# A change to a kernel

A Trainium2 kernel in raw Bass. Each change is traced through the code before it is run; then its result is given, and at the end why.

## The inputs

From the reference program:

~~~python
D_MODEL = 1024
BATCH = 1
SEQ = 1024
DEPTH = 2
CHUNK = 64
N_MIXERS = 2
EPS = 1e-6
A_HEADS = 16
A_HEAD_DIM = 64
A_Q_RANK = 256
A_KV_RANK = 128
IDX_HEADS = 8
IDX_DIM = 64
TOPK_MAX = 256
Q_BLOCK = 128
A_PROJ = A_Q_RANK + A_KV_RANK + IDX_DIM + IDX_HEADS
B_HEAD = 64
B_HEADS = D_MODEL // B_HEAD
DECAY_RANK = 64
AAA_RANK = 64
GATE_RANK = 128
GN_EPS = 64e-5
D_FF = 2816
CONV_W = 3
N_A = (DEPTH + 1) // 2
N_B = DEPTH // 2
kernel_name = 'hybrid_dsa_rwkv7_convffn_adaln'
_drawn_inputs = setup_inputs
def setup_inputs(seed: int = 0) -> dict:
    key = jax.random.key(seed)
    ks = iter(jax.random.split(key, 48))
    f32 = jnp.float32
    D = D_MODEL
    H, dh, C = A_HEADS, A_HEAD_DIM, A_KV_RANK
    def nrm(shape, scale):
        return jax.random.normal(next(ks), shape, f32) * scale
    def gain(shape):
        return 1.0 + nrm(shape, 0.05)
    return {
        'x': nrm((BATCH, SEQ, D), 1.0),
        'c': nrm((BATCH, D), 1.0),
        'ada_w': nrm((DEPTH, D, 6 * D), 0.5 * D ** -0.5),
        'ada_b': nrm((DEPTH, 6 * D), 0.02),
        'norm_mix': gain((DEPTH, D)),
        'norm_ffn': gain((DEPTH, D)),
        'norm_final': gain((D,)),
        'a_w_in': nrm((N_A, D, A_PROJ), D ** -0.5),
        'a_q_norm': gain((N_A, A_Q_RANK)),
        'a_kv_norm': gain((N_A, C)),
        'a_kidx_g': gain((N_A, IDX_DIM)),
        'a_kidx_b': nrm((N_A, IDX_DIM), 0.02),
        'a_w_uq': nrm((N_A, A_Q_RANK, H * dh), A_Q_RANK ** -0.5),
        'a_w_qi': nrm((N_A, A_Q_RANK, IDX_HEADS * IDX_DIM), A_Q_RANK ** -0.5),
        'a_w_uk': nrm((N_A, H, C, dh), C ** -0.5),
        'a_w_uv': nrm((N_A, H, C, dh), C ** -0.5),
        'a_w_o': nrm((N_A, H * dh, D), (H * dh) ** -0.5),
        'b_mu': jax.random.uniform(next(ks), (N_B, 6, D), f32),
        'b_w_r': nrm((N_B, D, D), D ** -0.5),
        'b_w_k': nrm((N_B, D, D), D ** -0.5),
        'b_w_v': nrm((N_B, D, D), D ** -0.5),
        'b_w_o': nrm((N_B, D, D), D ** -0.5),
        'b_w0': nrm((N_B, D), 0.5),
        'b_w1': nrm((N_B, D, DECAY_RANK), D ** -0.5),
        'b_w2': nrm((N_B, DECAY_RANK, D), 0.5 * DECAY_RANK ** -0.5),
        'b_a0': nrm((N_B, D), 0.1),
        'b_a1': nrm((N_B, D, AAA_RANK), D ** -0.5),
        'b_a2': nrm((N_B, AAA_RANK, D), 0.5 * AAA_RANK ** -0.5),
        'b_g1': nrm((N_B, D, GATE_RANK), D ** -0.5),
        'b_g2': nrm((N_B, GATE_RANK, D), GATE_RANK ** -0.5),
        'b_k_k': 0.85 + nrm((N_B, D), 0.05),
        'b_k_a': gain((N_B, D)),
        'b_r_k': nrm((N_B, B_HEADS, B_HEAD), 0.1),
        'b_gn_g': gain((N_B, D)),
        'b_gn_b': nrm((N_B, D), 0.02),
        'f_w_up': nrm((DEPTH, D, 2 * D_FF), D ** -0.5),
        'f_conv_w': nrm((DEPTH, CONV_W, 2 * D_FF), 0.6),
        'f_conv_b': nrm((DEPTH, 2 * D_FF), 0.02),
        'f_w_down': nrm((DEPTH, D_FF, D), D_FF ** -0.5),
    }
def setup_inputs(seed=0):
    import zlib
    import numpy as np
    out = dict(_drawn_inputs(seed))
    spreads = {}
    factors = {'a_q_norm': 2.908,
     'a_kv_norm': 6.264,
     'a_kidx_b': 5.265,
     'b_w1': 4.368,
     'b_w2': 4.084,
     'b_a0': 5.909,
     'b_k_k': 200.0,
     'b_k_a': 5.175,
     'b_gn_g': 27.645,
     'b_gn_b': 38.073,
     'f_conv_b': 6.689,
     'norm_ffn': 4.375}
    for name, (base, spread) in spreads.items():
        noise = np.random.default_rng([zlib.crc32(name.encode()), seed]).standard_normal(out[name].shape)
        drawn = base * np.exp(spread * noise) if base else spread * noise
        out[name] = __import__('jax').numpy.asarray(drawn.astype(out[name].dtype))
    for name, factor in factors.items():
        out[name] = (out[name] * factor).astype(out[name].dtype)
    return out
~~~

## The kernel

This version passes the check below. Parts that the changes do not touch are left out, as marked.

~~~python
from collections import namedtuple
from contextlib import ExitStack
import concourse.bass as bass
from concourse import mybir
F32 = mybir.dt.float32
F32R = mybir.dt.float32r
U8 = mybir.dt.uint8
I32 = mybir.dt.int32
I16 = mybir.dt.int16
BF16 = mybir.dt.bfloat16
ACT = mybir.ActivationFunctionType
ALU = mybir.AluOpType
AX_X = mybir.AxisListType.X
P = 128
S = 1024
D = 1024
KT = D // P
TT = S // P
HALF = 512
NH = S // HALF
PAIRS = KT
CHUNK = 64
# ... lines 23 to 46 left out
def param_columns():
    col, at, rows = {}, 0, []
# ... lines 49 to 59 left out
def alloc(k, stack):
    nc = k.nc
    k.sb = lambda name, shape, dt=F32: stack.enter_context(nc.sbuf_tensor(name, shape, dt))
    k.sem = lambda name: stack.enter_context(nc.semaphore(name))
# ... lines 64 to 70 left out
    k.ps = [stack.enter_context(nc.psum_tensor(f"ps{i}", [P, S], F32)) for i in range(4)]
    k.w_raw = [k.sb(f"w_raw{i}", [P, KT, P]) for i in range(2)]
    k.w_hi = [k.sb(f"w_hi{i}", [P, KT, P], F32R) for i in range(2)]
    k.w_lo = [k.sb(f"w_lo{i}", [P, KT, P], F32R) for i in range(2)]
    k.w_mu = k.sb("w_mu", [P, KT // 2, P])
# ... lines 76 to 79 left out
    k.w_used = k.sem("w_used")
    k.stage_done = k.sem("stage_done")
    k.stages = 0
    k.blocks = k.hi_extra = 0
    k.landed = [0, 0]
    k.parts = {"pe": [], "act": [], "dve": [], "pool": [], "sp": []}
    k.norms = k.norm_lo = k.norm_hi = k.norm_acc = k.norm_t = 0
    k.nm = {n: k.sem("nm_" + n) for n in
            ("scale", "sq", "acc", "sum", "ms", "root", "rinv", "bcast", "t", "hi", "lo")}
def mod_col(layer, which, t=0):
    return layer * 48 + which * KT + t
def stage_end(k):
    k.stages += 1
    n = 3 * k.stages
    for name in ("pe", "act", "dve"):
        def barrier(eng, n=n):
            eng.drain().then_inc(k.stage_done, 1)
            eng.wait_ge(k.stage_done, n)
        k.parts[name].append(barrier)
    return n
def passes3(pe, out, w_hi, w_lo, x_hi, x_lo, first, last):
    pe.matmul(out, w_hi, x_hi, start=first, stop=False)
    pe.matmul(out, w_hi, x_lo, start=False, stop=False)
    return pe.matmul(out, w_lo, x_hi, start=False, stop=last)
def split_block(k, pool, s, kts, b, hi0):
    for n, tiles in enumerate((slice(0, kts // 2), slice(kts // 2, kts))):
        raw, hi = k.w_raw[s][:, tiles, :], k.w_hi[s][:, tiles, :]
        one = k.ones[:, 0:1].unsqueeze(2).to_broadcast([P, kts // 2, P])
        pool.tensor_tensor(hi, raw, one, ALU.mult).then_inc(k.w_hi_done, 1)
# ... lines 109 to 115 stand in the diff
            if extra:
                extra(sp, i, n)
            sp.wait_ge(k.w_split, i * count + (b0 + n + 1))
            sp.dma_start(k.w_raw[n % 2][:, 0:kts, :], source(i)).then_inc(k.w_landed[n % 2], 16)
# ... lines 120 to 125 stand in the diff
    def sp_part(sp):
        if trips is None:
            load(sp, 0)
        else:
            with sp.Fori(0, trips) as i:
                load(sp, i)
    def pool_part(pool):
        if trips is None:
            split(pool, 0)
        else:
            with pool.Fori(0, trips) as i:
                split(pool, i)
    k.parts["sp"].append(sp_part)
    k.parts["pool"].append(pool_part)
    total = count * (trips or 1)
    k.blocks += total
    for s in range(2):
        k.landed[s] += 8 * total
    return b0
def stream_weights(k, count, source):
    return stream_loop(k, count // 2, [(lambda i, s=s: source(i, s), KT) for s in range(2)])
def stream_pieces(k, blocks):
    b0, landed, hi0 = k.blocks, list(k.landed), k.hi_extra
    waits = []
    for n, pieces in enumerate(blocks):
        landed[n % 2] += 16 * len(pieces)
        waits.append(landed[n % 2])
    def sp_part(sp):
        for n, pieces in enumerate(blocks):
            sp.wait_ge(k.w_split, b0 + n + 1)
            for c0, c1, src in pieces:
                sp.dma_start(k.w_raw[n % 2][:, :, c0:c1], src).then_inc(k.w_landed[n % 2], 16)
    def pool_part(pool):
        for n in range(len(blocks)):
            pool.wait_ge(k.w_landed[n % 2], waits[n])
            pool.wait_ge(k.w_used, b0 + n + 1)
# ... lines 162 to 167 left out
def block_done(k, eng, b):
    eng.wait_ge(k.w_used, b + 3)
def wait_split(k, pe, b, kt=None, kts=KT):
    if kt == 0:
        pe.wait_ge(k.w_half, b + 1)
    elif kt is None or kt == kts // 2:
        pe.wait_ge(k.w_split, b + 3)
def setup_stage(k, a):
# ... lines 176 to 178 left out
    def sem(name):
        owned.append(sems.enter_context(nc.semaphore(name)))
        return owned[-1]
    with ExitStack() as st:
        sb = lambda name, shape, dt=F32: st.enter_context(nc.sbuf_tensor(name, shape, dt))
# ... lines 184 to 187 left out
        nsq = [sb(f"nsq{i}", [P, S]) for i in range(2)]
# ... lines 189 to 237 left out
    def pe_part(pe):
        pe.sem_inc(k.w_used, 2)
# ... lines 240 to 242 left out
        for i, (at, rows) in enumerate(PTILES):
# ... lines 244 to 257 left out
        for kt in range(KT):
# ... lines 259 to 265 left out
    def act_part(act):
        n = 0
        for i, tile in enumerate(PARAM_ROWS):
            at = 0
            for name, rows in tile:
# ... lines 271 to 274 left out
                elif name.startswith("kidx"):
                    src = a.a_kidx_g if name == "kidx_g" else a.a_kidx_b
# ... lines 277 to 291 left out
        for kt in range(KT):
# ... lines 293 to 297 left out
        for i, (at, rows) in enumerate(PTILES):
# ... lines 299 to 372 left out
def norm_stage(k, gain, layer=None, which=None, hi=None, lo=None, plain=None, keep=None, t=None):
# ... lines 374 to 382 left out
    halves = 1 if modulated else 2
# ... lines 384 to 410 left out
    def dve_part(dve):
# ... lines 412 to 428 left out
        for half in range(halves):
            cols = slice(half * (S // halves), (half + 1) * (S // halves))
# ... lines 431 to 447 left out
def ffn_stage(k, a, layer):
# ... lines 449 to 454 left out
        sb = lambda name, shape, dt=F32: st.enter_context(nc.sbuf_tensor(f"{name}_{layer}", shape, dt))
# ... lines 456 to 465 left out
        before = 3 * k.stages
# ... lines 467 to 482 left out
    UPS = 2 * FF_TILES
# ... lines 484 to 517 left out
    b0 = stream_loop(k, None, [(lambda i, n=n: up_block(0, 0, n), KT) for n in range(UPS)], first_loads)
# ... lines 519 to 529 left out
    def pe_up(pe, T, O, b, first=False, mod=None):
        if first:
# ... lines 532 to 534 left out
            for kt in range(KT):
                pe.wait_ge(k.nm["lo"], norm0 + kt + 1)
                for n in range(2):
                    wait_split(k, pe, b + n, kt)
                    for half in range(NH):
                        cols = slice(half * HALF, (half + 1) * HALF)
# ... lines 541 to 544 left out
        for n in range(2 if first else 0, UPS):
# ... lines 546 to 553 left out
            for kt in range(KT):
                wait_split(k, pe, b + n, kt)
                for half in range(NH):
                    cols = slice(half * HALF, (half + 1) * HALF)
                    last = passes3(pe, k.ps[n][:, cols], k.w_hi[n % 2][:, kt, :], k.w_lo[n % 2][:, kt, :],
                                   hn_hi[:, kt, cols], hn_lo[:, kt, cols], kt == 0, kt == KT - 1)
            last.then_inc(k.w_used, 1)
    def pe_down(pe, T, O, b, q, T_up=None):
        for m in range(KT):
# ... lines 563 to 568 left out
            for kt in range(FF_TILES):
                wait_split(k, pe, b + m, kt, FF_TILES)
                for half in range(NH):
                    cols = slice(half * HALF, (half + 1) * HALF)
# ... lines 573 to 575 left out
            last.then_inc(k.w_used, 1)
# ... lines 577 to 586 left out
        pe_up(pe, tiles0, outs0, b0, first=True)
# ... lines 588 to 594 left out
    def act_up(act, i, q, T, b, slot):
        col = lambda base, s: k.pc[:, bass.ds(i * (2 * FF_TILES) + (q * FF_TILES + s + base), 1)]
        for s in range(FF_TILES):
            for wi in range(2):
                block_done(k, act, b + (2 * s + wi))
                act.wait_ge(f["g_free"], T + (s + 1))
                act.activation(u[wi][:, 2:S + 2], k.ps[2 * s + wi][:, :], ACT.Copy).then_inc(f["u_copy"], 1)
# ... lines 602 to 606 left out
            act.activation(g_hi[:, slot * FF_TILES + s, :], c[1][:, :], ACT.Copy).then_inc(f["g_hi"], 1)
    def dve_up(dve, i, q, T, slot, between=None):
        for s in range(FF_TILES):
# ... lines 610 to 622 left out
            dve.tensor_tensor(g_lo[:, slot * FF_TILES + s, :], c[1][:, :],
                              g_hi[:, slot * FF_TILES + s, :].bitcast(F32), ALU.subtract).then_inc(f["g_free"], 1)
            if s == 0 and between:
                between()
    def dve_down(dve, b, last=False):
# ... lines 628 to 650 left out
    def dve_part(dve):
        dve.wait_ge(k.nm["lo"], norm0 + KT)
# ... lines 653 to 657 left out
        with dve.Fori(0, PARTS // 2) as i:
            for q in range(2):
                def between():
                    if q == 0:
                        dve_mod(dve, i, 1)
                    else:
                        dve_mod_end(dve, i)
                        dve_mod(dve, i + 1, 0)
                dve_up(dve, i, q + 1, i * (2 * FF_TILES) + (tiles0 + (q + 1) * FF_TILES), 1 - q,
                       between if layer == 0 else None)
# ... lines 668 to 670 left out
        dve_down(dve, b2, last=True)
# ... lines 672 to 675 left out
    stage_end(k)
def split_tiles(k, name, src, hi, lo, landed=None):
    hi_done, lo_done = k.sem(name + "_hi_done"), k.sem(name + "_lo_done")
    def act_part(act):
        for kt in range(KT):
            if landed:
                act.wait_ge(landed[kt], 16)
            act.activation(hi[:, kt, :], src[:, kt, :], ACT.Copy).then_inc(hi_done, 1)
    def dve_part(dve):
        for kt in range(KT):
            dve.wait_ge(hi_done, kt + 1)
            dve.tensor_tensor(lo[:, kt, :], src[:, kt, :], hi[:, kt, :].bitcast(F32), ALU.subtract
                              ).then_inc(lo_done, 1)
# ... lines 689 to 706 stand in the diff
                                   x_hi[:, kt, cols], x_lo[:, kt, cols], kt == 0, kt == KT - 1)
            last.then_inc(k.w_used, 1)
        front.pe_end(pe)
    def dve_part(dve):
        for m in range(KT):
            block_done(k, dve, b0 + m)
            gate = gate_col + m
            dve.scalar_tensor_tensor(out=k.h[:, m, :], in0=k.ps[m % 3][:, :], scalar=k.mod[:, gate:gate + 1],
                                     in1=k.h[:, m, :], op0=ALU.mult, op1=ALU.add).then_inc(resid, 1)
            front.dve(dve, m)
    def act_part(act):
        for m in range(KT):
            act.wait_ge(resid, m + 1)
            front.act(act, m)
# ... lines 721 to 726 stand in the diff
    sb = lambda st, name, shape, dt=F32: st.enter_context(nc.sbuf_tensor("d_" + name, shape, dt))
    before = 3 * k.stages
    spill = nc.dram_tensor("dsa_h", (KT, P, S), F32, kind="Internal").ap()
    kidx = sb(perm, "kidx", [P, S])
    lat = sb(perm, "lat", [P, 3 * S])
# ... lines 732 to 765 left out
    b0 = stream_pieces(k, [[(0, P, w_in[:, :, 0:P])], [(0, P, w_in[:, :, P:2 * P])],
# ... lines 767 to 783 left out
    sem = {n: sems.enter_context(nc.semaphore("d_" + n)) for n in (
        "w_landed", "spilled", "kidx_low",
        "m_acc", "m_ps", "m_done",
        "evac", "cmat", "wi_ps", "wi_done", "cent_ps", "cent", "sq", "sum", "ms", "root", "rinv", "bcast", "kidx", "lat",
        "scale", "iota", "edge", "near",
        "qi_ps", "qi_sb", "pre_ps", "pre_sb",
# ... lines 790 to 798 left out
    def hs(h):
        return slice(64 * h, 64 * h + 64)
    def bank(i):
        return k.ps[i // 2][:, (i % 2) * HALF:(i % 2 + 1) * HALF]
    def dist_of(s, c0=0, c1=None):
        at = s * (s + 1) // 2 * P
# ... lines 805 to 808 left out
    BITS = 32
    SIGNED = (5, 6)
    COMMON = 20
# ... lines 812 to 826 left out
    def sp_part(sp):
        sp.wait_ge(k.stage_done, before)
        for dst, src in ((w_uq, a.a_w_uq[0].rearrange("(t p) n -> p t n", p=P)),
# ... lines 830 to 832 left out
            sp.dma_start(dst, src).then_inc(sem["w_landed"], 16)
        for kt in range(KT):
# ... lines 835 to 837 left out
        for kt in range(KT):
# ... lines 839 to 842 left out
        for kt in range(KT):
# ... lines 844 to 851 left out
    def pe_prep(pe):
        def block(m, kt):
            wait_split(k, pe, b0 + m, kt)
            for n in range(NH):
                cols = slice(n * HALF, (n + 1) * HALF)
# ... lines 857 to 860 left out
        for kt in range(KT):
# ... lines 862 to 869 left out
        for n in range(NH):
            cols = slice(n * HALF, (n + 1) * HALF)
# ... lines 872 to 953 left out
    def blocks(A):
# ... lines 955 to 1036 left out
        last.then_inc(sem["y_ps"], 1)
    def pe_attention(pe):
# ... lines 1039 to 1056 left out
        for o in range(3 * PAIRS):
# ... lines 1058 to 1062 left out
            for c in range(NH):
                cols = slice(c * HALF, (c + 1) * HALF)
# ... lines 1065 to 1117 left out
    def act_attention(act):
# ... lines 1119 to 1133 left out
        for o in range(3 * PAIRS):
            m, src = o % PAIRS, k.ps[2 + o % 2]
# ... lines 1136 to 1166 left out
                        act.wait_ge(sem["y_ps"], A - 1)
# ... lines 1168 to 1171 left out
                act.wait_ge(sem["y_ps"], A)
# ... lines 1173 to 1203 left out
    def settle(dve, i, r):
        own, signed, first, last = SEARCHES[i]
        cols = slice(own[0] - 2, own[-1] - 1)
# ... lines 1207 to 1209 left out
        if signed is not None:
# ... lines 1211 to 1214 left out
            cols = slice(min(cols.start, one.start), max(cols.stop, one.stop))
# ... lines 1216 to 1275 left out
    SECOND, ALONE, LAST = 2 * PAIRS + 1, 2 * PAIRS + 1 + COMMON, 6 * PAIRS
# ... lines 1277 to 1282 left out
    def rounds_alone(A):
        if ALONE <= A < LAST - 4:
            at = lambda n: COMMON + (BITS - COMMON) * (n - ALONE) // (LAST - 4 - ALONE)
            return 2, range(at(A), at(A + 1))
        if LAST - 1 <= A < LAST + 6:
            at = lambda n: COMMON + (BITS - COMMON) * (n - LAST + 1) // 7
# ... lines 1289 to 1369 left out
                pool.wait_ge(sem["y_ps"], 8)
# ... lines 1371 to 1385 left out
def late_mods(k, a, room, nsq, w0, ready, x, x_hi, x_lo):
# ... lines 1387 to 1393 left out
    b0 = stream_loop(k, None, [(lambda i, m=m: w_o[:, :, m * P:(m + 1) * P], KT) for m in range(KT)])
# ... lines 1395 to 1397 left out
        w, kt = w0 + n // KT, n % KT
# ... lines 1399 to 1415 left out
    def pe_part(pe):
        for m in range(KT):
            if m >= 3:
                pe.wait_ge(resid, m - 2)
            for kt in range(KT):
# ... lines 1421 to 1423 left out
                for n in range(NH):
                    cols = slice(n * HALF, (n + 1) * HALF)
# ... lines 1426 to 1432 left out
        w, kt = n // KT, n % KT
# ... lines 1434 to 1458 left out
    x_ready = split_tiles(k, "d_o", x, x_hi, x_lo)
# ... lines 1460 to 1464 left out
def rwkv_project(k, a, scr, pool_const, pieces):
    nc = k.nc
    st = ExitStack()
    sb = lambda name, shape, dt=F32: st.enter_context(nc.sbuf_tensor("rp_" + name, shape, dt))
    sem = {n: k.sem("rp_" + n) for n in ("const", "t", "x", "hi", "lo", "hid", "w2", "half", "free", "sec", "ev")}
    RING = 4
    stored = [k.sem(f"rp_stored{i}") for i in range(2)]
    before = 3 * k.stages
    hn = sb("hn", [P, KT, S + 1])
    x_hi, x_lo = sb("x_hi", [P, KT, S + 1], F32R), sb("x_lo", [P, KT, S + 1], F32R)
# ... lines 1475 to 1486 left out
    b0, landed0, hi_done0 = k.blocks, list(k.landed), 2 * k.blocks + k.hi_extra
# ... lines 1488 to 1495 left out
    def halves(n):
        return slice(n * (KT // 2), (n + 1) * (KT // 2))
# ... lines 1498 to 1520 left out
    def scaled_pool(pool, j, n):
        kts, at = halves(n), hi_done0 + 5 * (2 * j + n)
        cur, prev = k.w_raw[j][:, kts, :], k.w_mu[:, :, :]
        hi = [k.w_hi[s][:, kts, :] for s in range(2)]
        lo = [k.w_lo[s][:, kts, :] for s in range(2)]
# ... lines 1526 to 1548 left out
    def split_pool(pool, j, n):
        kts = halves(n)
        one = k.ones[:, 0:1].unsqueeze(2).to_broadcast([P, KT // 2, P])
        for s in range(2):
            raw, hi = k.w_raw[s][:, kts, :], k.w_hi[s][:, kts, :]
# ... lines 1554 to 1574 left out
            act.wait_ge(sem["lo"], n - 2)
# ... lines 1576 to 1578 left out
        i, kt = n // KT, n % KT
# ... lines 1580 to 1583 left out
        act.activation(x_hi[:, n % KT, 1:S + 1], x[n % 3][:, :], ACT.Copy).then_inc(sem["hi"], 1)
    def mix_act(act, i):
        for kt in range(KT):
# ... lines 1587 to 1590 left out
        for kt in range(2):
# ... lines 1592 to 1600 left out
        for kt in range(KT):
            n = KT * i + kt
            dve.wait_ge(sem["hi"], n + 1)
            dve.tensor_tensor(x_lo[:, kt, 1:S + 1], x[n % 3][:, :], x_hi[:, kt, 1:S + 1].bitcast(F32), ALU.subtract
                              ).then_inc(sem["lo"], 1)
# ... lines 1606 to 1608 left out
        for kt in range(KT):
# ... lines 1610 to 1629 left out
    def second_pe(pe, o):
# ... lines 1631 to 1635 left out
        if o < KT:
            for n in range(NH):
                cols = slice(n * HALF, (n + 1) * HALF)
# ... lines 1639 to 1642 left out
        else:
            for h in range(2):
                m = 2 * (o - KT) + h
                for n in range(NH):
                    cols = slice(n * HALF, (n + 1) * HALF)
# ... lines 1648 to 1651 left out
    def pair_pe(pe, j):
        i, last_of = (j - R0) // (KT // 2), (j - R0) % (KT // 2) == KT // 2 - 1
        for kt in range(KT):
# ... lines 1655 to 1660 left out
                pe.wait_ge(sem["lo"], KT * i + kt + 1)
# ... lines 1662 to 1664 left out
            for s in range(2):
# ... lines 1666 to 1669 left out
                for n in range(NH):
                    cols = slice(n * HALF, (n + 1) * HALF)
# ... lines 1672 to 1686 left out
    def store(act, n, row, m, done, count):
        act.wait_ge(done, count)
        act.dma_start(scr[row, m, :, :], stage[n % RING][:, :]).then_inc(stored[n // 2 % 2], 16)
# ... lines 1690 to 1693 left out
    def second_act(act, o, n):
# ... lines 1695 to 1702 left out
        for h in range(2):
            row, m = ((W_, A_)[h], o) if o < KT else (G_, 2 * (o - KT) + h)
            store(act, n + h, row, m, sem["ev"], n + h + 1)
    def pair_act(act, j, n):
        act.wait_ge(k.w_used, b0 + 2 * j + 4)
        row, i = (R_, K_, V_)[(j - R0) // (KT // 2)], (j - R0) % (KT // 2)
        for s in range(2):
            act.activation(slot_act(act, n + s), k.ps[bank_pair(j)[s]][:, :], ACT.Copy).then_inc(sem["ev"], 1)
        for s in range(2):
            store(act, n + s, row, 2 * i + s, sem["ev"], n + s + 1)
    def act_part(act):
        act.wait_ge(sem["const"], 4)
        act.wait_ge(k.nm["hi"], hn_done)
        act.wait_ge(k.nm["lo"], lo0 + KT)
        ahead_act(act, 0)
        act.wait_ge(k.w_used, b0 + 4)
        act.activation(wa_h[0:64, :], k.ps[0][0:64, :], ACT.Tanh).then_inc(sem["hid"], 1)
        act.activation(wa_h[64:P, :], k.ps[0][64:P, :], ACT.Copy).then_inc(sem["hid"], 1)
        for kt in range(KT):
            if kt == KT - 1:
                act.wait_ge(k.w_used, b0 + 6)
# ... lines 1724 to 1756 left out
def rwkv_stage(k, a):
    nc = k.nc
    scr = nc.dram_tensor("rwkv_scratch", (6, PAIRS, P, S), F32, kind="Internal").ap()
    yscr = nc.dram_tensor("rwkv_y", (PAIRS, P, S), F32, kind="Internal").ap()
    st = consts = ExitStack()
    sb = lambda name, shape, dt=F32: st.enter_context(nc.sbuf_tensor("rc_" + name, shape, dt))
    C64 = CHUNK
# ... lines 1764 to 1773 left out
    def hs(h):
        return slice(64 * h, 64 * h + 64)
    consts_done = [0]
    CONST_PIECES = 9
    def pool_const(pool, piece):
# ... lines 1779 to 1787 left out
        def level(lv, part):
# ... lines 1789 to 1793 left out
            lo = part * half
# ... lines 1795 to 1802 left out
        elif piece == 3:
# ... lines 1804 to 1808 left out
            for h in range(2):
                done(pool.memset(heads2[hs(h), h:h + 1], 1.0))
                done(pool.memset(same[hs(h), hs(h)], 1.0))
            done(pool.memset(carry[:, :], 1.0))
            done(pool.memset(carry[:, :].rearrange("p (c t) -> p c t", t=CHUNK)[:, :, 0:1], 0.0))
        elif piece == 4:
            for part in range(2):
                level(0, 1 - part)
                for c in range(2):
                    done(pool.tensor_copy(first[hs(c), part, :], mask[hs(c), hs(c)]))
            level(1, 1)
            for c in range(2):
                done(pool.tensor_copy(first[hs(c), 2, :], mask[hs(c), hs(c)]))
        elif piece < CONST_PIECES:
            level(piece - 3, 1)
            for c in range(2):
                done(pool.tensor_copy(block[hs(c), piece - 5, :], mask[hs(c), hs(c)]))
# ... lines 1826 to 1828 left out
    before = 3 * k.stages
    st = ExitStack()
    BLK = S // P
    LV = range(1, 6)
    STEPS = 2 * BLK
    UPD = STEPS - 2
    T_A, T_B, T_K, G_M, G_BR, G_KA, G_KR = range(7)
# ... lines 1836 to 1866 stand in the diff
    y_lo = st.enter_context(nc.sbuf_tensor("rc_y_lo", [P, KT, S], F32R))
    nsq = st.enter_context(nc.sbuf_tensor("rc_nsq", [P, 3, S], F32))
    st.close()
    def bank(i):
        return k.ps[i // 2][:, (i % 2) * HALF:(i % 2 + 1) * HALF]
    def two(i):
        return k.ps[i][:, :].rearrange("p (b c) -> p b c", b=2)
    def at(x):
        return slice(x * C64, (x + 1) * C64)
    sem = {n: k.sem("rc_" + n) for n in (
        "k_ld", "w_ld", "a_ld", "r_ld", "v_ld", "g_ld", "gn_ld", "store", "omka",
        "sq", "km1", "na", "km", "scan", "cump", "exp", "pend", "sum", "max", "rs", "kk",
        "ar1", "kt", "rk", "b", "ar0", "bt", "bon_ps", "bon", "bv",
        "t_ps", "t_sb", "g2_ps", "g2_sb", "g3_ps", "g3_sb", "id_sb", "tb_ps", "tb_sb", "ks_ps", "ks_sb",
        "s0_ps", "sx", "s_ps", "s_sb", "q_ps", "q_sb", "y_ps", "y_sb",
        "s1", "yc", "ysq", "vrs", "gn", "z", "tp", "y")}
    for n in ("z_ps", "z_sb", "u_ps", "u_sb", "l_ps", "l_sb"):
        sem[n] = [k.sem(f"rc_{n}{x}") for x in range(2)]
# ... lines 1885 to 1887 left out
    def halves(i):
        return slice(i * HALF, (i + 1) * HALF)
# ... lines 1890 to 1892 left out
    def sp_part(sp):
        sp.wait_ge(k.stage_done, before)
        def load_k(q):
            sp.wait_ge(sem["kk"], 2 * q)
            sp.wait_ge(sem["km"], q)
            sp.dma_start(k_in, scr[K_, q, :, :]).then_inc(sem["k_ld"], 16)
        def load_w(q):
            sp.wait_ge(sem["ar0"], q)
# ... lines 1901 to 1910 left out
        def load_gn(p):
            sp.wait_ge(sem["gn"], p)
            sp.dma_start(gng, a.b_gn_g[0:1, p * P:(p + 1) * P].to_broadcast([P, P])).then_inc(sem["gn_ld"], 16)
        def store(p):
            sp.wait_ge(sem["y"], p + 1)
            sp.dma_start(yscr[p, :, :], g_in[:, :]).then_inc(sem["store"], 16)
            sp.wait_ge(sem["store"], 16 * (p + 1))
# ... lines 1918 to 1926 left out
        for p in range(PAIRS):
# ... lines 1928 to 1931 left out
                load_k(p + 2)
                load_w(p + 2)
                load_a(p + 2)
            if p:
# ... lines 1936 to 1942 stand in the diff
        act.wait_ge(sem["ar0"], q)
        act.activation(kk[:, :], k_in, ACT.Square, scale=col("b_k_k", q)).then_inc(sem["sq"], 1)
    def km1_act(act, q):
        act.wait_ge(sem["a_ld"], 16 * q + 16)
        act.wait_ge(sem["omka"], 1)
        act.wait_ge(sem["rk"], q)
        act.wait_ge(sem["kt"], q)
        if q >= 3:
            act.wait_ge(sem["s1"], 6 * (q - 2))
        act.activation(km[:, :], a_in, ACT.Identity, bias=omka[:, q:q + 1], scale=col("b_k_a", q)
                       ).then_inc(sem["km1"], 1)
    def decay_act(act, q):
        act.wait_ge(sem["scan"], 2 * q + 2)
        act.wait_ge(sem["ar1"], q)
# ... lines 1957 to 1972 left out
    def ln_act(act, q, i):
        act.wait_ge(sem["max"], 2 * q + i + 1)
        act.activation(kk[:, halves(i)], kk[:, halves(i)], ACT.Ln).then_inc(sem["rs"], 1)
    def rs_act(act, q, i):
        act.wait_ge(sem["rs"], 4 * q + i + 1)
        act.activation(kk[:, halves(i)], kk[:, halves(i)], ACT.Exp, scale=-0.5).then_inc(sem["rs"], 1)
# ... lines 1979 to 1981 left out
        dve.wait_ge(sem["kt"], q)
        dve.tensor_tensor_scan(cum[:, halves(i)], carry[:, halves(i)], w_in[:, halves(i)], 0.0, ALU.mult, ALU.add
                               ).then_inc(sem["scan"], 1)
    def rkw_dve(dve, q):
        dve.wait_ge(sem["bon_ps"], q)
        dve.tensor_scalar(rkw[:, :], heads2[:, :], col("b_r_k", q), None, ALU.mult).then_inc(sem["bon"], 1)
    def max_dve(dve, q, i):
        dve.wait_ge(sem["sum"], 2 * q + i + 1)
        dve.tensor_scalar(kk[:, halves(i)], bank(6 + i), 1e-24, None, ALU.max).then_inc(sem["max"], 1)
    def kk_dve(dve, q, i):
        dve.wait_ge(sem["rs"], 4 * q + i + 3)
        dve.scalar_tensor_tensor(out=kk[:, halves(i)], in0=k_in[:, halves(i)], scalar=col("b_k_k", q),
                                 in1=kk[:, halves(i)], op0=ALU.mult, op1=ALU.mult).then_inc(sem["kk"], 1)
    def bon_dve(dve, q):
        dve.wait_ge(sem["bon_ps"], q + 1)
        if q >= 2:
            dve.wait_ge(sem["bv"], q - 1)
        dve.tensor_copy(bonus[:, q % 2, :], bank(6)[:, 0:STEPS]).then_inc(sem["bon"], 1)
    def sums_pe(pe, q):
# ... lines 2001 to 2004 left out
        for i in range(2):
            pe.matmul(bank(6 + i), same[:, :], kk[:, halves(i)], start=True, stop=True).then_inc(sem["sum"], 1)
# ... lines 2007 to 2013 left out
    def blocks(t):
        return t.rearrange("p (b t) -> p b t", t=P)
    def before_sum(eng, q):
        eng.wait_ge(sem["scan"], 2 * q + 2)
        eng.tensor_tensor(w_in, cum[:, :], w_in, ALU.subtract).then_inc(sem["cump"], 1)
    def scaled_key(eng, q):
        eng.wait_ge(sem["km1"], q + 1)
        eng.wait_ge(sem["k_ld"], 16 * q + 16)
        eng.tensor_tensor(km[:, :], km[:, :], k_in, ALU.mult).then_inc(sem["km"], 1)
# ... lines 2023 to 2025 left out
    def receive_pool(pool, q):
        pool.wait_ge(sem["exp"], 3 * q + 1)
        pool.wait_ge(sem["r_ld"], 16 * q + 16)
        if q >= 2:
            pool.wait_ge(sem["q_sb"], 4 * (q - 1))
        pool.tensor_tensor(ar[q % 2][:, :, 1, :], blocks(r_in), blocks(dec[:, :]), ALU.mult).then_inc(sem["ar1"], 1)
    def early_pool(pool, q):
        pool.wait_ge(sem["exp"], 3 * q + 3)
        pool.wait_ge(sem["km"], q + 1)
# ... lines 2035 to 2037 left out
        pool.tensor_tensor(k_t[:, :], km[:, :], cum[:, :], ALU.mult).then_inc(sem["kt"], 1)
    def bonus_key(pool, q):
        pool.wait_ge(sem["ar1"], q + 1)
        pool.wait_ge(sem["km"], q + 1)
        pool.tensor_tensor(r_in, r_in, km[:, :], ALU.mult).then_inc(sem["rk"], 1)
    def receiving_key(eng, q):
        eng.wait_ge(sem["kk"], 2 * q + 2)
        eng.wait_ge(sem["exp"], 3 * q + 3)
        eng.tensor_tensor(ar[q % 2][:, :, 0, :], blocks(kk[:, :]), blocks(w_in), ALU.mult).then_inc(sem["ar0"], 1)
# ... lines 2047 to 2056 left out
    def s1_dve(dve, p, i):
        g = slice(i * BLK, (i + 1) * BLK)
        dve.wait_ge(sem["y_sb"], p + 1)
        dve.tensor_reduce(sm[:, 0, g], heads(flat(y_n)[:, halves(i)]), AX_X, ALU.add).then_inc(sem["s1"], 1)
        if i:
            dve.wait_ge(sem["s1"], 6 * p + 2)
            dve.tensor_scalar(sm[:, 1, :], sm[:, 0, :], 1.0 / 64, None, ALU.mult).then_inc(sem["s1"], 1)
    def s2_dve(dve, p, i):
        g = slice(i * BLK, (i + 1) * BLK)
        dve.wait_ge(sem["ysq"], p + 1)
        dve.tensor_reduce(sm[:, 2, g], heads(km[:, halves(i)]), AX_X, ALU.add).then_inc(sem["s1"], 1)
        if i:
            dve.wait_ge(sem["s1"], 6 * p + 5)
            dve.tensor_scalar(sm[:, 3, :], sm[:, 2, :], 1.0 / 64, GN_EPS, ALU.mult, ALU.add).then_inc(sem["s1"], 1)
    def log_act(act, p):
        act.wait_ge(sem["s1"], 6 * p + 6)
        act.activation(sm[:, 4, :], sm[:, 3, :], ACT.Ln).then_inc(sem["vrs"], 1)
    def root_act(act, p):
        act.wait_ge(sem["vrs"], 2 * p + 1)
        act.activation(sm[:, 5, :], sm[:, 4, :], ACT.Exp, scale=-0.5).then_inc(sem["vrs"], 1)
# ... lines 2077 to 2080 left out
    def squares(eng, p):
        eng.wait_ge(sem["yc"], 2 * p + 1)
        eng.wait_ge(sem["rk"], min(p + 3, PAIRS))
        eng.tensor_tensor(km[:, :], flat(y_n), flat(y_n), ALU.mult).then_inc(sem["ysq"], 1)
    def gain(eng, p):
# ... lines 2086 to 2093 left out
        eng.wait_ge(sem["bv"], p + 1)
        eng.tensor_tensor(flat(y_n), flat(y_n), bv[:, :], ALU.add).then_inc(sem["z"], 1)
    def bonus_pool(pool, p):
# ... lines 2097 to 2100 left out
        pool.tensor_tensor(heads(bv[:, :]), heads(flat(v_n)), bonus[:, p % 2, :].unsqueeze(2).to_broadcast(wide), ALU.mult
                           ).then_inc(sem["bv"], 1)
# ... lines 2103 to 2118 left out
    step_out = bank(7)[:, 0:C64]
    def transposes_pe(pe, p, x):
# ... lines 2121 to 2123 left out
        else:
            if p:
                pe.wait_ge(sem["q_sb"], 4 * p)
# ... lines 2127 to 2129 left out
            pe.wait_ge(sem["kt"], p + 1)
            pe.wait_ge(sem["ar0"], p + 1)
            pe.wait_ge(sem["bt"], p + 1)
        for i, src in enumerate((ar[u][:, x, 0, :], b_t[:, block_x], k_t[:, block_x], v_t[:, block_x])):
            last = pe.transpose(bank(6)[:, i * P:(i + 1) * P], src, k.ident[:, :])
        last.then_inc(sem["t_ps"], 1)
    def removed_pe(pe, p, x):
# ... lines 2137 to 2139 left out
        else:
            pe.wait_ge(sem["ar1"], p + 1)
            pe.wait_ge(sem["ar0"], p + 1)
            pe.wait_ge(sem["bt"], p + 1)
            if p:
                pe.wait_ge(sem["q_sb"], 4 * p)
# ... lines 2146 to 2158 left out
    def key_pe(pe, p, x):
# ... lines 2160 to 2163 left out
            pe.wait_ge(sem["kt"], p + 1)
            if p:
                pe.wait_ge(sem["sx"], 2 * p)
        for c in range(2):
            for h in range(2):
                pe.matmul(g[hs(c), h, 0:C64], ar[u][hs(h), x, 0, hs(c)], k_t[hs(h), toks(x, c)], start=True, stop=True)
        for c in range(2):
            for h in range(2):
                last = pe.matmul(g[hs(c), h, C64:P], k_t[hs(h), toks(x, c)], ar[u][hs(h), x, 1, hs(c)],
                                 start=True, stop=True)
        last.then_inc(sem["g3_ps"], 1)
    def chain_pe(pe, p, e):
# ... lines 2176 to 2178 left out
        if e == 1:
            pe.wait_ge(sem["sx"], 2 * p + 2)
            pe.wait_ge(sem["q_ps"], 2 * p + 2)
            pe.wait_ge(sem["q_sb"], 4 * p + 4)
        else:
            pe.wait_ge(sem["s_sb"], UPD * p + e - 1)
# ... lines 2185 to 2194 stand in the diff
    def levels_pe(pe, p, lv):
        for h in range(2):
            if lv > LV[0]:
                pe.wait_ge(sem["u_sb"][h], 5 * p + lv - 1)
            else:
# ... lines 2200 to 2202 left out
            for x in range(BLK):
                for c in range(2):
                    last = pe.matmul(bank(4 + h)[hs(1 - c), at(x)], tg[hs(c), x, h, G_M, :], ul[hs(c), 0, h, x, :],
                                     start=True, stop=True)
            last.then_inc(sem["z_ps"][h], 1)
        for h in range(2):
# ... lines 2209 to 2213 left out
            for x in range(BLK):
                for c in range(2):
                    begin = lv == LV[0] and x == 0
                    u_last = pe.matmul(bank(h)[hs(c), at(x)], ul[hs(1 - c), 1, h, x, :], z[hs(1 - c), h, x, :],
# ... lines 2218 to 2225 left out
    def both_out(c):
        return k.ps[(3, 1)[c]][:, :].rearrange("p (x w t) -> p x w t", w=2, t=C64)
# ... lines 2228 to 2231 left out
    def tail_pe(pe, p):
# ... lines 2233 to 2258 left out
        last.then_inc(sem["q_ps"], 1)
# ... lines 2260 to 2271 left out
        last.then_inc(sem["q_ps"], 1)
    def eye_act(act):
        for out in (ul[:, 0, :, :, :], ul[:, 1, :, :, :], z[:, :, :, :]):
            act.activation(out.rearrange("p h x c -> p (h x) c"),
                           id64[:, :].unsqueeze(1).to_broadcast([P, 2 * BLK, C64]), ACT.Copy).then_inc(sem["id_sb"], 1)
    def y_act(act, p):
        act.wait_ge(sem["y_ps"], p + 1)
        if p:
            act.wait_ge(sem["tp"], p)
        act.activation(y_n[:, :, :].rearrange("p x (h c) -> p h x c", h=2),
                       two(2).rearrange("p h (x c) -> p h x c", x=BLK), ACT.Copy).then_inc(sem["y_sb"], 1)
    def copies_act(act, p, x):
# ... lines 2284 to 2288 left out
        if x == 0 and p:
            act.wait_ge(sem["bv"], p)
        act.activation(v_n[:, x, :], bank(6)[:, 3 * P:4 * P], ACT.Copy).then_inc(sem["t_sb"], 1)
    def levels_act(act, p, lv, h):
        act.wait_ge(sem["u_ps"][h], 5 * p + lv)
        act.activation(ul[:, 0, h, :, :].rearrange("p x c -> p (x c)"), bank(h), ACT.Copy).then_inc(sem["u_sb"][h], 1)
# ... lines 2295 to 2298 left out
    def tail_act(act, p):
        for i in range(4):
            h, x0 = part_of(i)
            act.wait_ge(sem["tb_ps"], 4 * p + i + 1)
            act.activation(tb[:, x0:x0 + 4, h, :, :], four(TB[i]), ACT.Copy).then_inc(sem["tb_sb"], 1)
# ... lines 2304 to 2324 left out
    def removed_dve(dve, p, x):
# ... lines 2326 to 2332 left out
        src = g[:, :, :].rearrange("p h (i c) -> p i h c", c=C64)[:, 2:4, :, :]
        dve.copy_predicated(ul[:, :, :, x, :], first[:, 0:2, :].unsqueeze(2).to_broadcast([P, 2, 2, C64]), src
# ... lines 2335 to 2340 left out
    def levels_dve(dve, p, lv, h):
        dve.wait_ge(sem["z_ps"][h], 5 * p + lv)
        src = bank(4 + h).rearrange("p (x c) -> p x c", c=C64)
        if lv == LV[0]:
            dve.copy_predicated(z[:, h, :, :], first[:, 2, :].unsqueeze(1).to_broadcast([P, BLK, C64]), src
                                ).then_inc(sem["z_sb"][h], 1)
        else:
            dve.tensor_tensor(z[:, h, :, :], src, block[:, lv - 2, :].unsqueeze(1).to_broadcast([P, BLK, C64]), ALU.mult
                              ).then_inc(sem["z_sb"][h], 1)
# ... lines 2350 to 2358 stand in the diff
        sums_pe(pe, 0)
        bon_pe(pe, 0)
        for p in range(PAIRS):
            transposes_pe(pe, p, 0)
            removed_pe(pe, p, 0)
# ... lines 2364 to 2374 left out
                sums_pe(pe, p + 1)
            for lv in LV:
                levels_pe(pe, p, lv)
                if lv == 2 and p + 1 < PAIRS:
                    bon_pe(pe, p + 1)
# ... lines 2380 to 2386 stand in the diff
        km1_act(act, 0)
        for i in range(2):
            ln_act(act, 0, i)
        for i in range(2):
            rs_act(act, 0, i)
# ... lines 2392 to 2396 left out
        for p in range(PAIRS):
# ... lines 2398 to 2415 left out
            for lv in LV:
                for s in range(2):
                    levels_act(act, p, lv, s)
                    if more and (lv, s) in ((1, 1), (2, 0)):
                        ln_act(act, q, 1 - s)
                    if p and (lv, s) == (3, 1):
                        log_act(act, p - 1)
                        root_act(act, p - 1)
# ... lines 2424 to 2432 stand in the diff
            scan_dve(dve, 0, i)
        before_sum(dve, 0)
        rkw_dve(dve, 0)
        for i in range(2):
# ... lines 2437 to 2483 left out
            s1_dve(dve, PAIRS - 1, s)
        centre(dve, PAIRS - 1)
        squares(dve, PAIRS - 1)
        for s in range(2):
# ... lines 2488 to 2493 stand in the diff
        bonus_key(pool, 0)
        early_pool(pool, 0)
        for p in range(PAIRS):
            q = p + 1
# ... lines 2498 to 2514 left out
            bonus_pool(pool, p)
    k.parts["sp"].append(sp_part)
    k.parts["pool"].append(pool_all)
    k.parts["dve"].append(dve_const)
# ... lines 2519 to 2533 stand in the diff
    nc = k.nc
    RING = 4
    with ExitStack() as st:
        y = st.enter_context(nc.sbuf_tensor("y", [P, KT, S], F32))
        row = [st.enter_context(nc.sbuf_tensor(f"out_row{i}", [P, D], F32)) for i in range(RING)]
# ... lines 2539 to 2552 left out
    def act_part(act):
        for tt in range(0, TT, 2):
# ... lines 2555 to 2557 left out
            act.activation(row[tt % RING][:, :], k.ps[banks[tt % 3]][:, :], ACT.Copy).then_inc(copied[0], 1)
# ... lines 2559 to 2628 left out
~~~

## The check

Each version is built for the chip and then run in the instruction-level simulator with its race detector on. The run must end, and the outputs must be finite and agree with the reference within bounds. A version can fail by a data race, a semaphore race, a deadlock, NaN or inf, wrong values, a read of memory that it has not written, or a refusal by the build. The simulator fills memory that was never written with NaN and refuses most reads of bytes that still belong to an earlier tile.

## Change 1, to the kernel above

~~~diff
--- before.py
+++ after.py
@@ -109,7 +109,7 @@
         pool.wait_ge(k.w_hi_done, b * 2 + (hi0 + n + 1))
         pool.tensor_tensor(k.w_lo[s][:, tiles, :], raw, hi.bitcast(F32), ALU.subtract
                            ).then_inc(k.w_split if n else k.w_half, 1)
-def stream_loop(k, trips, blocks, extra=None):
+def stream_loop(k, trips, blocks, extra=None, between=None):
     b0, landed0, hi0, count = k.blocks, list(k.landed), k.hi_extra, len(blocks)
     def load(sp, i):
         for n, (source, kts) in enumerate(blocks):
@@ -120,6 +120,8 @@
     def split(pool, i):
         for n, (_, kts) in enumerate(blocks):
             s, b = n % 2, i * count + (b0 + n)
+            if between:
+                between(pool, n)
             pool.wait_ge(k.w_landed[s], i * (8 * count) + (landed0[s] + 16 * (n // 2) + 16))
             pool.wait_ge(k.w_used, b + 1)
             split_block(k, pool, s, kts, b, hi0)
@@ -689,18 +691,16 @@
     k.parts["act"].append(act_part)
     k.parts["dve"].append(dve_part)
     return lo_done
-def project_residual(k, name, w, nsq, x_hi, x_lo, x_ready, gate_col):
-    b0 = stream_loop(k, None, [(lambda i, m=m: w[:, :, m * P:(m + 1) * P], KT) for m in range(KT)])
+def project_residual(k, name, w, nsq, x_hi, x_lo, begun, gate_col, extra, between):
+    b0 = stream_loop(k, None, [(lambda i, m=m: w[:, :, m * P:(m + 1) * P], KT) for m in range(KT)], extra, between)
     resid = k.sem(name + "_resid")
     front = NormFront(k, [nsq[:, i, :] for i in range(2)], k.ps[3][:, HALF:HALF + TT], nsq[:, 2, :])
     def pe_part(pe):
-        for m in range(KT):
+        for m in range(begun, KT):
             if m >= 3:
                 pe.wait_ge(resid, m - 2)
             for kt in range(KT):
                 wait_split(k, pe, b0 + m, kt)
-                if m == 0:
-                    pe.wait_ge(x_ready, kt + 1)
                 for n in range(NH):
                     cols = slice(n * HALF, (n + 1) * HALF)
                     last = passes3(pe, k.ps[m % 3][:, cols], k.w_hi[m % 2][:, kt, :], k.w_lo[m % 2][:, kt, :],
@@ -721,6 +721,7 @@
     k.parts["pe"].append(pe_part)
     k.parts["act"].append(act_part)
     k.parts["dve"].append(dve_part)
+    return b0
 def dsa_stage(k, a):
     nc = k.nc
     perm, early, scratch = ExitStack(), ExitStack(), ExitStack()
@@ -1836,31 +1837,40 @@
     raw = sb("raw", [P, 4, S])
     r_in, k_in, w_in, a_in = (raw[:, i, :] for i in range(4))
     v_t = sb("v_t", [P, S])
-    ar = [sb(f"ar{i}", [P, BLK, 2, P]) for i in range(2)]
+    ar1 = sb("ar1", [P, BLK, 2, P])
     b_t = sb("b_t", [P, S])
     k_t = sb("k_t", [P, S])
-    p_end = [sb(f"p_end{i}", [P, STEPS]) for i in range(2)]
-    bonus = sb("bonus", [P, 2, STEPS])
-    gng = k.w_mu[:, 1, :]
     dec = sb("dec", [P, S])
     kk = sb("kk", [P, S])
-    km = sb("km", [P, S])
     cum = sb("cum", [P, S])
-    sm = sb("sm", [P, 6, STEPS])
-    rkw = sb("rkw", [P, 2])
     v_n = sb("v_n", [P, BLK, P])
-    y_n = sb("y_n", [P, BLK, P])
-    g_in = sb("g_in", [P, S])
-    bv = sb("bv", [P, S])
     tg = sb("tg", [P, BLK, 2, 7, C64])
     ul = sb("ul", [P, 2, 2, BLK, C64])
     z = sb("z", [P, 2, BLK, C64])
     tb = sb("tb", [P, BLK, 2, 2, C64])
     ks = sb("ks", [P, BLK, 2, 2, C64])
+    ar = [sb("ar0", [P, BLK, 2, P]), ar1]
+    km = sb("km", [P, S])
+    y_n = sb("y_n", [P, BLK, P])
+    g_in = sb("g_in", [P, S])
+    bv = sb("bv", [P, S])
     sx = sb("sx", [P, BLK, 2, C64])
-    q_t, mt = (k.w_raw[i][:, :, :].rearrange("p a (b t) -> p (a b t)", t=C64).rearrange("p (c x t) -> p c x t", c=2, t=C64)
-               for i in range(2))
+    p_end = [sb(f"p_end{i}", [P, STEPS]) for i in range(2)]
+    bonus = sb("bonus", [P, 2, STEPS])
+    sm = sb("sm", [P, 6, STEPS])
+    rkw = sb("rkw", [P, 2])
+    gng = k.w_mu[:, 1, :]
     state = [k.w_mu[:, 0, i * C64:(i + 1) * C64] for i in range(2)]
+    def steps_of(p, i):
+        if p + 1 < PAIRS:
+            room = k.w_raw[i][:, :, :].rearrange("p a (b t) -> p (a b t)", t=C64)
+        else:
+            room = ar[0][:, 4 * i:4 * i + 4, :, :].rearrange("p x w t -> p (x w t)")
+        return room.rearrange("p (c x t) -> p c x t", c=2, t=C64)
+    def q_of(p):
+        return steps_of(p, 0)
+    def m_of(p):
+        return steps_of(p, 1)
     st.close()
     y_t = st.enter_context(nc.sbuf_tensor("rc_y_t", [P, KT, S], F32))
     y_hi = st.enter_context(nc.sbuf_tensor("rc_y_hi", [P, KT, S], F32R))
@@ -1936,7 +1946,6 @@
                 load_gn(p)
                 store(p - 1)
             sp.dma_start(g_in[:, :], scr[G_, p, :, :]).then_inc(sem["g_ld"], 16)
-        store(PAIRS - 1)
     def square_act(act, q):
         act.wait_ge(sem["k_ld"], 16 * q + 16)
         act.wait_ge(sem["b"], q)
@@ -2185,10 +2194,10 @@
         now = state[e % 2] if e > 1 else sx[:, 0, 0, :]
         if e <= UPD:
             for h in range(2):
-                last = pe.matmul(step_out[hs(h), :], mt[hs(h), c, x, :], now[hs(h), :], start=True, stop=True)
+                last = pe.matmul(step_out[hs(h), :], m_of(p)[hs(h), c, x, :], now[hs(h), :], start=True, stop=True)
             last.then_inc(sem["s_ps"], 1)
         for h in range(2):
-            last = pe.matmul(bank(4 + h)[hs(c), at(x)], q_t[hs(h), c, x, :], now[hs(h), :],
+            last = pe.matmul(bank(4 + h)[hs(c), at(x)], q_of(p)[hs(h), c, x, :], now[hs(h), :],
                              start=False, stop=True, skip_group_check=True)
         if e > UPD:
             last.then_inc(sem["y_ps"], 1)
@@ -2350,9 +2359,9 @@
     def tail_dve(dve, p):
         dve.wait_ge(sem["q_ps"], 2 * p + 1)
         for c in range(2):
-            dve.tensor_tensor(q_t[:, c, :, :], both_out(c)[:, :, 1, :], ar[p % 2][:, :, 1, hs(c)], ALU.add
+            dve.tensor_tensor(q_of(p)[:, c, :, :], both_out(c)[:, :, 1, :], ar[p % 2][:, :, 1, hs(c)], ALU.add
                               ).then_inc(sem["q_sb"], 1)
-            dve.tensor_tensor(mt[:, c, :, :], both_out(c)[:, :, 0, :],
+            dve.tensor_tensor(m_of(p)[:, c, :, :], both_out(c)[:, :, 0, :],
                               id64[:, :].unsqueeze(1).to_broadcast([P, BLK, C64]), ALU.add).then_inc(sem["q_sb"], 1)
     def pe_all(pe):
         pe.wait_ge(masks, 1)
@@ -2380,7 +2389,28 @@
             tail_pe(pe, p)
         for e in range(STEPS):
             chain_pe(pe, PAIRS - 1, e)
+        for kt in range(KT - 1):
+            out_pe(pe, 0, kt)
+        for kt in range(3):
+            out_pe(pe, 1, kt)
         back_pe(pe, PAIRS - 1)
+        for kt in range(3, KT - 2):
+            out_pe(pe, 1, kt)
+        out_pe(pe, 0, KT - 1)
+        for kt in range(KT - 2, KT):
+            out_pe(pe, 1, kt)
+    def out_pe(pe, m, kt):
+        wait_split(k, pe, b0 + m, kt)
+        if kt < KT - 1:
+            pe.wait_ge(lo_done, kt + 1)
+        else:
+            pe.wait_ge(lo_last, 1)
+        for n in range(NH):
+            cols = halves(n)
+            last = passes3(pe, k.ps[m][:, cols], k.w_hi[m][:, kt, :], k.w_lo[m][:, kt, :], y_hi[:, kt, cols], y_lo[:, kt, cols],
+                           kt == 0, kt == KT - 1)
+        if kt == KT - 1:
+            last.then_inc(k.w_used, 1)
     def act_all(act):
         act.wait_ge(masks, 1)
         square_act(act, 0)
@@ -2424,9 +2454,16 @@
                     if more and (lv, s) in ((3, 1), (4, 0)):
                         rs_act(act, q, 1 - s)
             tail_act(act, p)
+        for kt in range(KT - 1):
+            act.wait_ge(y_back[kt], 16)
+            high_act(act, kt, y_t[:, kt, :])
         y_act(act, PAIRS - 1)
         log_act(act, PAIRS - 1)
         root_act(act, PAIRS - 1)
+        act.wait_ge(sem["y"], PAIRS)
+        high_act(act, KT - 1, g_in[:, :])
+    def high_act(act, kt, src):
+        act.activation(y_hi[:, kt, :], src, ACT.Copy).then_inc(hi_done, 1)
     def dve_all(dve):
         dve.wait_ge(masks, 1)
         for i in range(2):
@@ -2488,6 +2525,9 @@
             s2_dve(dve, PAIRS - 1, s)
         gain(dve, PAIRS - 1)
         gate_dve(dve, PAIRS - 1)
+        dve.wait_ge(hi_done, KT)
+        dve.wait_ge(sem["y"], PAIRS)
+        dve.tensor_tensor(y_lo[:, KT - 1, :], g_in[:, :], y_hi[:, KT - 1, :].bitcast(F32), ALU.subtract).then_inc(lo_last, 1)
     def pool_all(pool):
         negate_pool(pool, 0)
         receive_pool(pool, 0)
@@ -2519,15 +2559,24 @@
     k.parts["pe"].append(pe_all)
     k.parts["act"].append(act_all)
     k.parts["dve"].append(dve_all)
-    stage_end(k)
-    y_back = [k.sem(f"rc_y_back{kt}") for kt in range(KT)]
-    def act_back(act):
-        act.wait_ge(sem["store"], 16 * PAIRS)
-        for kt in range(KT):
-            act.dma_start(y_t[:, kt, :], yscr[kt, :, :]).then_inc(y_back[kt], 16)
-    k.parts["act"].append(act_back)
-    lo_done = split_tiles(k, "rc_y", y_t, y_hi, y_lo, y_back)
-    project_residual(k, "rc", a.b_w_o[0].rearrange("(k p) n -> p k n", p=P), nsq, y_hi, y_lo, lo_done, mod_col(1, 2))
+    y_back = [k.sem(f"rc_y_back{kt}") for kt in range(KT - 1)]
+    hi_done, lo_done, lo_last = (k.sem("rc_y_" + n) for n in ("hi", "lo", "lo_last"))
+    def loads_sp(sp, i, n):
+        if n == 0:
+            sp.wait_ge(sem["y_ps"], PAIRS - 1)
+        if n == 2:
+            sp.wait_ge(sem["q_sb"], 4 * PAIRS)
+            sp.wait_ge(sem["q_ps"], 2 * PAIRS)
+            for kt in range(KT - 1):
+                sp.dma_start(y_t[:, kt, :], yscr[kt, :, :]).then_inc(y_back[kt], 16)
+    def lows_pool(pool, n):
+        if n == 1:
+            for kt in range(KT - 1):
+                pool.wait_ge(hi_done, kt + 1)
+                pool.tensor_tensor(y_lo[:, kt, :], y_t[:, kt, :], y_hi[:, kt, :].bitcast(F32), ALU.subtract
+                                   ).then_inc(lo_done, 1)
+    b0 = project_residual(k, "rc", a.b_w_o[0].rearrange("(k p) n -> p k n", p=P), nsq, y_hi, y_lo, 2, mod_col(1, 2),
+                          loads_sp, lows_pool)
     stage_end(k)
     consts.close()
 def out_stage(k, a):
~~~

### Trace

1. The diff, hunk by hunk.
 - `stream_loop` gains `between`, called on Pool before each block's waits.
 - `project_residual` takes `begun`, `extra` and `between`, drops the `x_ready` wait and returns `b0`.
 - rwkv buffers are reordered: `ar` becomes `[ar0, ar1]` with `ar1` early. `q_t`/`mt` become `q_of(p)`/`m_of(p)`, which for pair 7 lie in `ar[0]`.
 - `store(PAIRS - 1)` goes.
 - `chain_pe` and `tail_dve` use the new views.
 - `out_pe` runs blocks 0 and 1 of the output projection around `back_pe(7)`.
 - ACT gets `high_act`. DVE gets the last `y_lo` row.
 - The inner `stage_end`, `act_back` and `split_tiles` are replaced by `loads_sp` (SP) and `lows_pool` (Pool).

2. Overlay layout. `st` is closed, then `y_t`, `y_hi`, `y_lo` and `nsq` are allocated over the same bytes. Taking stack order from `raw` (KiB per partition): raw 0-16, v_t 16-20, ar1 20-28, b_t 28-32, k_t 32-36, dec 36-40, kk 40-44, cum 44-48, v_n 48-52, tg 52-80, ul 80-88, z 88-92, tb 92-100, ks 100-108, ar0 108-116, km 116-120, y_n 120-124, g_in 124-128, bv 128-132, sx 132-136. The new tensors: y_t 0-32, y_hi 32-64, y_lo 64-96, nsq 96-108. The reorder thus keeps ar0, km, y_n, g_in, bv, sx and the small tiles clear. `v_n` falls under `y_hi[:, 4, :]`. The removed barrier had ordered all PE, ACT and DVE work before these reuses, so each one must now be ordered by waits, directly or through other engines.

3. `q_of(7)`, `m_of(7)`. `ar[0][:, 4i:4i+4]` holds 4·2·128 = 1024 elements, equal to 2·8·64. Is ar0 still read? Pair 6 used it, in PE work and `tail_dve(6)`. `tail_dve(7)` writes only after `q_ps` reaches 15, on PE later than pair 6, and `transposes_pe(7, 0)` waits for `q_sb` 28 before that, so `tail_dve(6)` is known complete too. It reads ar1 and writes ar0, so there is no in-place hazard.

4. Weight loads. `loads_sp` at n=0 waits `y_ps >= 7`, which chain 6 posts on its last matmul (e=15). Matmuls complete in program order, so the w_raw reads of pair 6 are over. SP's own `w_split` waits b0+1 and b0+2 pass on the initial count of two. Pair 7 uses no w_raw. This closes.

5. Is there a deadlock? At n=2 `extra` stands before the `w_split` wait, so SP waits only for `q_sb >= 32` and `q_ps >= 16` (pair 7's tail), then issues seven loads. ACT does highs 0-6, Pool splits block 0, does the lows, then splits block 1. PE runs out 0 for kt 0-6, out 1 for kt 0-2, then `back_pe(7)`. ACT's `y_act(7)` needs `y_ps` 8, posted before `out_pe`. `gate_dve` gives `y` = 8, then high 7, `lo_last`, and out 0 kt 7. No cycle appears in the printed lines.

6. DRAM order. Rows 0-6 of yscr are stored by `store(p - 1)` in SP's loop, each followed by `sp.wait_ge(sem["store"], 16 * (p + 1))`. Row 7 is taken straight from `g_in`, after `sem["y"]` reaches 8. The removed store is covered.

7. PSUM. `out_pe` writes ps[0] and ps[1]. `tail_dve(7)` reads ps[1] through `both_out(1)`; chain e=1 waits `q_sb` 32 before any `out_pe`. ps[2] is written by m=2 only after `lo_last`, past `y_act(7)`. The banks of `back_pe` are in lines left out.

8. y_t over raw, v_t, ar1, b_t. Readers of pair 7 are the transposes, the removed/key products and `tail_dve`, before q_ps 16 or q_sb 32. The Pool and DVE readers of raw feed products which PE waits for (`ar0`, `ar1`, `kt`, `bt`). `bonus_key` in r_in feeds `bon_pe(7)`, run inside pair 6. This also holds.

9. y_hi rows 0-3 over k_t, dec, kk, cum: the producers of `ar`, `k_t` and the like read these, and PE consumed them before q_ps 16. Rows 5-7 and y_lo lie over tg, ul, z and tb, read by PE up to the tail. `nsq` waits for `resid`, later still.

10. y_hi row 4 over `v_n`. Who reads v_n late? `bonus_pool(7)`: `pool.tensor_tensor(heads(bv[:, :]), heads(flat(v_n)), ...).then_inc(sem["bv"], 1)`, the last item of Pool's loop body. The writer is ACT's `high_act(act, 4, y_t[:, 4, :])`, behind `act.wait_ge(y_back[kt], 16)` alone. Does y_back imply `bv` = 8? SP issued it after `y_ps >= 7`, `q_sb >= 32` and `q_ps >= 16`, all posted by PE and DVE.

11. Paths from Pool into those counts are searched. `bon_dve(7)` waits `bv` 6. `copies_act(7, 0)` waits `bv` 7: this is the guard for overwriting v_n, but it covers pair 6. `gain(7)` waits `bv` 8, but on DVE after chain 7. SP's first wait that follows Pool's work after the bonus is `w_split >= b0 + 3` at n=2, and `extra` runs before it. Pool's own `lows_pool` is after the bonus in Pool order, but ACT's highs do not wait for it. So no printed line orders the Pool read of v_n before ACT's write of the same 4 KiB.

12. Could it be ordered by time? The bonus may run during pair 7's levels, and the write follows a DMA and four activations, so values are likely right. That is not an ordering; the Trainium skill's architecture page states that engines run in parallel and synchronise only through semaphores. Hidden lines of `tail_pe`, `tail_act` or the DVE loop could hold a `bv` 8 wait, but nothing printed shows one.

13. Remaining places. DVE's last y_lo row waits `hi_done` 8, and that row over tb is free. `w_used` rises in block order. Pool reads y_t and y_hi in SBUF only, which is legal for it.

14. Weighing: the only open access is `v_n` under `y_hi[:, 4, :]`, read by `bonus_pool(7)` and overwritten by `high_act` with no wait on `bv`. The forecast is a data race reported there; the remaining doubt is a wait in the lines left out.

Verdict before the run: it fails with a data race (chance of passing: 35 in 100).

### Result

The version failed with a data race.

~~~text
RaceCondition: Single-core race (core 0)
WRITE(rc_y_hi) without proper synchronization with prior op READ(rc_v_n) which is Pool instruction #898, but this WRITE is only synchronized with Pool instructions through #897.
Prior Instruction I-2306 :  PL TensorTensor wait:S[rc_z]>=7 out=[dt.float32@rc_bv_set:[[1024, 128], [1, 1024]]] in=[dt.float32@rc_v_n_set:[[1024, 128], [1, 1024]], dt.float32@rc_bonus_set+16:[[32, 128], [1, 16], [0, 64]]] op=AluOpType.mult  update:S[rc_bv]++1
Current Instruction I-21222 : ACT Activation wait:S[rc_y_back4]>=16 out=[dt.float32r@rc_y_hi_set+4096:[[8192, 128], [1, 1024]]] in=[dt.float32@rc_y_t_set+4096:[[8192, 128], [1, 1024]], 0, 1, 0] func=ActivationFunctionType.Copy  update:S[rc_y_hi]++1
~~~

## Trying a fix

Steps 10 and 11 found this fault. The unsynchronised read of rc_v_n, Pool #898, I-2306, is bonus_pool(7), waiting rc_z>=7; the rc_y_hi write at +4096, I-21222, is high_act for row 4, behind rc_y_back4>=16 only. ACT must wait for rc_bv 8.

~~~diff
--- before.py
+++ after.py
@@ -2456,4 +2456,6 @@
             tail_act(act, p)
         for kt in range(KT - 1):
+            if kt == 0:
+                act.wait_ge(sem["bv"], PAIRS)
             act.wait_ge(y_back[kt], 16)
             high_act(act, kt, y_t[:, kt, :])
~~~

bonus_pool(7) itself posts the eighth bv, so ACT's highs now follow the v_n read. The bonus needs z 7 from pair 6 and likely pair 7 copies, all ahead of ACT's high loop, so no cycle shows; no count or space changes. The detector stopped at row 4 with the output blocks still to come, so a later overlay or PSUM race, such as one in the left-out back_pe, may have been hidden. That is the main doubt. Chance of passing: 83 in 100.

The patched version passed the check.

The run confirms the wait on `bv`; the patched version was not run on a chip. The patch cures the fault but orders more than needed: set at `kt == 0`, it holds rows 0 to 3 too, which lie clear of `v_n`, and gives up their overlap with `bonus_pool(7)`. ACT's wait would do at `kt == 4`. Nor must it be ACT that waits: SP could wait for `bv` 8 before it issues that row's load, and `y_back[4]` would carry the order to ACT.

## Why change 1 failed

The deciding rule comes from the Trainium skill's architecture page: engines order only through semaphores, and unsynchronised access to the same memory is a real hazard. A chip could therefore lose the bonus operand; not run.

Before the change `stage_end` and `act.wait_ge(sem["store"], 16 * PAIRS)` stood ahead of the reuse. The last store waits for `y` 8, which DVE likely posts at the end of its work, behind the eighth `bv`; the lines that would show it are left out.

The trace in hindsight. The forecast was right. Steps 10 and 11 decided it, and both hold. The layout in step 2 recounts correctly where it matters, with row 4 at 48 to 52 KiB. Step 12 left open whether hidden lines "could hold a `bv` 8 wait"; the message settles that no such order reaches the write. Step 11's placing of the `bv` 8 wait in `gain(7)`, step 8's `bon_pe(7)` dependence on `bonus_key`, and step 4's initial count of two rest partly on left-out lines. Step 7 left the banks of `back_pe` open; the patched version passed, so the check found no race there.

To carry over. When a barrier between overlaid buffers is replaced by individual waits, list the last reads and writes of each old buffer on every engine, Pool included, and by DMAs, and for each find the semaphores that carry its completion to the new writer, directly or through other engines.
